# A change to a kernel

A Trainium2 kernel in Tile. Each change is traced through the code before it is run; then its result is given, and at the end why.

## The inputs

From the reference program:

~~~python
D_MODEL = 1024
BATCH = 1
SEQ = 512
DEPTH = 1
N_MEM = 256
GDN_HEADS = 8
GDN_DK = 128
GDN_DV = 128
GDN_KW = GDN_HEADS * GDN_DK
GDN_VW = GDN_HEADS * GDN_DV
SHORT_CONV = 4
CHUNK = 64
CONV_CH = D_MODEL
CONV_WIDTH = 31
XATTN_HEADS = 4
XATTN_HD = D_MODEL // XATTN_HEADS
D_FF = 2816
QKV_W = 2 * GDN_KW + GDN_VW
IN_SIZES = (QKV_W, GDN_VW, GDN_HEADS, GDN_HEADS, 2 * CONV_CH, 2 * D_MODEL)
IN_WIDTH = QKV_W + GDN_VW + 2 * GDN_HEADS + 2 * CONV_CH + 2 * D_MODEL
DN_ALPHA = (2 * DEPTH) ** 0.25
DN_BETA = (8 * DEPTH) ** -0.25
LN_EPS = 1e-5
RMS_EPS = 1e-6
_first_inputs = first_inputs
_narrow_inputs = first_inputs
HEAD_DIM = 64
RET_HEADS = 8
NSA_HEADS = 8
NSA_KV_HEADS = 2
NSA_GROUP = NSA_HEADS // NSA_KV_HEADS
D_RET = RET_HEADS * HEAD_DIM
D_NSA = NSA_HEADS * HEAD_DIM
D_MIX = D_RET + D_NSA
D_KV = NSA_KV_HEADS * HEAD_DIM
N_BRANCH = 3
RET_CHUNK = 128
ROPE_THETA = 10000.0
CMP_BLOCK = 32
CMP_STRIDE = 16
CMP_HIDDEN = 256
SLC_BLOCK = 64
SLC_TOPK = 16
EPS = 1e-6
def setup_inputs(seed=0):
    out = dict(first_inputs(seed))
    for name, value in second_inputs(seed + 1).items():
        if name != "x":
            out[name + "_2"] = value
    for name, value in third_inputs(seed + 2).items():
        if name != "x":
            out[name + "_3"] = value
    return out
def setup_inputs(seed=0):
    import zlib
    import numpy as np
    out = dict(_drawn_inputs(seed))
    spreads = {}
    factors = {'b_gate_3': 8.0}
    for name, (base, spread) in spreads.items():
        noise = np.random.default_rng([zlib.crc32(name.encode()), seed]).standard_normal(out[name].shape)
        drawn = base * np.exp(spread * noise) if base else spread * noise
        out[name] = __import__('jax').numpy.asarray(drawn.astype(out[name].dtype))
    for name, factor in factors.items():
        out[name] = (out[name] * factor).astype(out[name].dtype)
    return out
~~~

## The kernel

This version passes the check below. Parts that the changes do not touch are left out, as marked.

~~~python
import math
from contextlib import ExitStack
import numpy as np
import concourse.bass as bass
import concourse.tile as tile
from concourse import mybir
from concourse._compat import with_exitstack
FT = mybir.dt.float32
FR = mybir.dt.float32r
AF = mybir.ActivationFunctionType
OP = mybir.AluOpType
AX = mybir.AxisListType
PSUM = bass.MemoryType.PSUM
DRAM = bass.MemoryType.DRAM
T = 512
D = 1024
FF = 2816
ALPHA = 2.0 ** 0.25
LN_EPS = 1e-5
RMS_EPS = 1e-6
NEG = -1e30
MARKS = None
CONV_LATER = 150
NA_FROM = (0, 8, 24, 32)
NA_KIND = (2, 1, 1, 0)
def shape_constants():
# ... lines 27 to 48 left out
    rope = np.concatenate([c, c, -s, s], 1).reshape(4, 128, 128).transpose(1, 0, 2)
# ... lines 50 to 53 left out
    cr, sr, cc, sc = (np.asarray(v, f32) for v in (np.cos(ar), np.sin(ar), np.cos(ac), np.sin(ac)))
    axial = np.concatenate([cr, cr, cc, cc, -sr, sr, -sc, sc], 1).reshape(4, 128, 64).transpose(1, 0, 2)
    win = np.zeros((128, 3, 32), f32)
    for kind, w in enumerate((3, 1, 0)):
# ... lines 58 to 60 left out
        win[:, kind] = np.tile(np.where((kc >= start) & (kc < start + 16), 0.0, NEG), (8, 1))
# ... lines 62 to 75 left out
    def __init__(self, make, per=2):
        self.make, self.per, self.tiles = make, per, {}
    def pair(self, i):
        if i not in self.tiles:
            self.tiles[i] = (self.make(), self.make())
        return self.tiles[i]
    def hi(self, k):
        return self.pair(k // self.per)[0][:, k % self.per]
    def lo(self, k):
        return self.pair(k // self.per)[1][:, k % self.per]
@with_exitstack
def kernel_body(ctx: ExitStack, tc: tile.TileContext, a: dict, out: bass.AP, upto=99):
    nc = tc.nc
    V, A, G, PE, S = nc.vector, nc.scalar, nc.gpsimd, nc.tensor, nc.sync
    n_names = [0]
    def nm(x):
        n_names[0] += 1
        return f"{x}{n_names[0]}"
    cpool = ctx.enter_context(tc.tile_pool(name="cpool", bufs=1))
    xpool = ctx.enter_context(tc.tile_pool(name="xpool", bufs=4))
    ypool = ctx.enter_context(tc.tile_pool(name="ypool", bufs=7))
    dpool = ctx.enter_context(tc.tile_pool(name="dpool", bufs=1, space=DRAM))
    wpool = ctx.enter_context(tc.tile_pool(name="wpool", bufs=1))
    now = {"lo": V, ("sb", "wr"): (wpool, 2), ("sb", "wh"): (wpool, 4), ("sb", "wl"): (wpool, 4)}
    class room:
        def __init__(self, **tags):
            self.tags = tags
        def __enter__(self):
            self.stack = ExitStack()
            pool = self.stack.enter_context(tc.tile_pool(name=nm("sb"), bufs=1, reuse_waits="tile"))
            self.before = {t: now.get(("sb", t)) for t in self.tags}
            now.update({("sb", t): (pool, n) for t, n in self.tags.items()})
            return self
        def __exit__(self, *e):
            self.stack.close()
            now.update({("sb", t): v for t, v in self.before.items()})
    pspool = ctx.enter_context(tc.tile_pool(name="pspool", bufs=1, space=PSUM))
    turns = {}
    def banks(**tags):
        turns.clear()
        at = 0
        for t, n in tags.items():
            turns[t] = [at, n, 0]
            at += n
        assert at <= 8
    def work(tag, shape, dt=FT):
        pool, n = now["sb", tag]
        return pool.tile(list(shape), dt, tag=tag, name=nm(tag), bufs=n)
    def slot(dt=FR, shape=(128, 2, T), tag="m"):
        return work(tag, shape, dt)
    def xslot():
        return xpool.tile([128, 4, T], FR, tag="x", name=nm("x"))
    def t2(shape=(128, T), dt=FT):
        return work("t2", shape, dt)
    def t1(shape=(128, 128), dt=FT):
        return ypool.tile(list(shape), dt, tag="t1", name=nm("t1"))
    def tiny(shape, tag="tiny"):
        return ypool.tile(list(shape), FT, tag=tag, name=nm(tag), bufs=24 if tag == "tiny" else 6)
    def bank(shape=(128, T), tag="pj"):
        turn = turns[tag]
        i = turn[0] + turn[2] % turn[1]
        turn[2] += 1
        return pspool.tile(list(shape), FT, tag=f"bank{i}", name=nm("mm"), bufs=1)
    def tbank(shape=(128, 4, 128)):
        return bank(shape, "tp")
    pe_ns = [0.0]
    def mm(o, lhsT, rhs, start=True, stop=True):
        pe_ns[0] += 300.0
        PE.matmul(o, lhsT, rhs, start=start, stop=stop)
    def mm3(o, lh, rh, start, stop):
        pe_ns[0] += 650.0
        PE.matmul(o, lh[1], rh[0], start=start, stop=False)
        PE.matmul(o, lh[0], rh[1], start=False, stop=False)
        PE.matmul(o, lh[0], rh[0], start=False, stop=stop)
    def run(*gens):
        for g in gens:
            for _ in g:
                pass
    def seq(*gens):
        for g in gens:
            yield from g
    def interleave(*weighted):
        live = [[g, w, 0.0] for g, w in weighted]
        while live:
            it = min(live, key=lambda e: e[2] / e[1])
            before = pe_ns[0]
            try:
                next(it[0])
            except StopIteration:
                live.remove(it)
                continue
            it[2] += pe_ns[0] - before + 50.0
            yield
    ident = cpool.tile([128, 128], FT, name="ident")
    S.dma_start(ident, a["k_squares"][:, 0])
    nhalf = cpool.tile([128, 8], FT, name="nhalf")
    V.memset(nhalf, -0.5)
    cols = {}
    def columns(rows):
        r = t1()
        V.memset(r, 0.0)
        at = 0
# ... lines 178 to 184 left out
        c = cpool.tile([128, 128], FT, name=nm("cols"))
# ... lines 186 to 188 left out
    def rows128(name):
        return a[name].rearrange("o (r p) -> (o r) p", p=128)
    def bcast_row(name, n):
        t = cpool.tile([128, n], FT, name=nm("row"))
        ap = a[name]
        S.dma_start(t, bass.AP(tensor=ap.tensor, offset=ap.offset, ap=[[0, 128], [1, n]]))
        return t
    def wide_row(name):
        t = slot(FT, (128, D))
        ap = a[name]
        S.dma_start(t, bass.AP(tensor=ap.tensor, offset=ap.offset, ap=[[0, 128], [1, D]]))
        return t
    def dram_w(name):
        ap = a[name]
        return ap.rearrange("o r c -> (o r) c") if len(ap.shape) == 3 else ap
    def split(src, hi, lo, eng=None):
        A.copy(hi, src)
        (eng or V).tensor_sub(lo, src, hi.bitcast(FT))
    def wload(src, k0, kn, c0, cn, eng=None):
        n = kn * cn
        raw, hi, lo = work("wr", (128, 1024)), work("wh", (128, 1024), FR), work("wl", (128, 1024), FR)
        rv, hv, lv = (t[:, :n].rearrange("p (k c) -> p k c", k=kn) for t in (raw, hi, lo))
        S.dma_start(rv, src[k0 * 128:(k0 + kn) * 128, c0:c0 + cn].rearrange("(k p) c -> p k c", p=128))
        split(raw[:, :n], hi[:, :n], lo[:, :n], eng or now["lo"])
        return hv, lv
    def new_act():
        return Act(slot)
    def to_act(x, act, tt, kk):
        p = tbank()
        for j in range(4):
            PE.transpose(p[:, j], x[:, (4 * kk + j) * 128:(4 * kk + j + 1) * 128], ident)
        h, l = (t[:, :, tt * 128:(tt + 1) * 128] for t in act.pair(kk))
        split(p, h, l)
    def inv_sqrt(o, x, scale, eps, n):
        V.tensor_scalar(o, x, scale, eps, OP.mult, OP.add)
        G.tensor_tensor(o, o, nhalf[:, :n], OP.pow)
    def layer_norm_rows(y, st, g, b, done):
        mv = tiny((128, 2), "mv")
        V.bn_aggr(mv, st)
        r = tiny((128, 1), "lr")
        inv_sqrt(r, mv[:, 1:2], 1.0, LN_EPS, 1)
        for i in range(2):
            yh, gh, bh = (t[:, i * 512:(i + 1) * 512] for t in (y, g, b))
            V.scalar_tensor_tensor(yh, yh, mv[:, 0:1], gh, OP.subtract, OP.mult)
            V.scalar_tensor_tensor(yh, yh, r, bh, OP.mult, OP.add)
            done(i)
    def feature_proj(src, c0, nf, act, nk, consume, tag="pj", group=2):
        f = 0
        while f < nf:
# ... lines 238 to 253 left out
    def by_halves(jobs, act):
        ws = []
        for src, c0, banks in jobs:
            n = len(banks)
            ws.append([wload(src, k0, 8 // n, c0, n * 128, G) for k0 in range(0, 8, 8 // n)])
        for hf in range(2):
            ts_ = slice(hf * 256, (hf + 1) * 256)
            for (src, c0, banks), w in zip(jobs, ws):
# ... lines 262 to 268 left out
                yield
    def token_proj(src, c0, cn, act, nk, consume, tail=0):
        ps = [bank() for _ in range(4)]
        per = max(1, min(nk, 1024 // cn))
        chunks = [(k0, min(per, nk - k0)) for k0 in range(0, nk, per)]
        held = []
        def part(tt, k0, kn, h, l):
            ts_ = slice(tt * 128, (tt + 1) * 128)
            for k in range(kn):
                kk = k0 + k
                mm3(ps[tt][:, :cn], (act.hi(kk)[:, ts_], act.lo(kk)[:, ts_]), (h[:, k], l[:, k]),
                    kk == 0, kk == nk - 1)
# ... lines 281 to 288 left out
        for tt in range(4):
# ... lines 290 to 294 left out
    def residual(rows):
        ys = []
        for tt in range(4):
            y = slot(FT, (128, D))
            S.dma_start(y, rows[tt])
            ys.append(y)
        return ys
    def block_out(act, nk, src, ys, alpha, norm, key, dest=None, tail=3):
# ... lines 303 to 309 left out
        def first(tt, p):
            yh = ys[tt][:, :512]
            V.scalar_tensor_tensor(yh, yh, alpha, p, OP.mult, OP.add)
            if norm is not None:
                sts.append(tiny((128, 2, 6), "st"))
                V.bn_stats(sts[tt][:, 0], yh)
        def second(tt, p):
# ... lines 317 to 322 left out
            else:
                rows = dpool.tile([128, D], FT, name=nm("xd"))
                x_dram.setdefault(key, []).append(rows)
            plain = dest is None and key != "b1_4"
            def done(i):
                cs = slice(i * 512, (i + 1) * 512)
                A.dma_start(rows[:, cs], y[:, cs])
                if plain:
                    to_act(y, new, tt, i)
# ... lines 332 to 344 left out
        yield from token_proj(src, 512, 512, act, nk, second, tail=tail)
    def rms_rows(y):
        junk = slot(FT, (128, D))
        ss = tiny((128, 1))
        A.activation(junk, y, AF.Square, accum_out=ss)
        r = tiny((128, 1))
        inv_sqrt(r, ss, 1.0 / D, RMS_EPS, 1)
        return r
# ... lines 353 to 387 left out
        def part(c0):
            def consume(tt, p):
                y = ys[tt][:, c0:c0 + 512]
                V.scalar_tensor_tensor(y, y, ALPHA, p, OP.mult, OP.add)
            return consume
# ... lines 393 to 397 left out
    def load_x():
        act = Act(xslot, 4)
        acts["x"] = act
        xr = a["x"].rearrange("o t d -> (o t) d")
        for tt in range(4):
            y = slot(FT, (128, D))
            S.dma_start(y, xr[tt * 128:(tt + 1) * 128])
            to_act(y, act, tt, 0)
            to_act(y, act, tt, 1)
            x_dram.setdefault("x", []).append(xr[tt * 128:(tt + 1) * 128])
            yield
    KC = {}
    def setup_columns():
# ... lines 411 to 427 left out
        c = cpool.tile([128, 4], FT, name="c4")
# ... lines 429 to 433 left out
    def tap31(j, c):
        i = j * 8 + c
        return cols[f"taps{i // 124}"][:, i % 124:i % 124 + 1]
# ... lines 437 to 464 left out
        for tt in range(4):
# ... lines 466 to 504 left out
        pt = tbank()
        for tt in range(4):
            PE.transpose(pt[:, tt, :16], ab[:16, tt * 128:(tt + 1) * 128], ident[:16, :16])
        small = work("gsmall", (128, 12, 32))
        def sm(i):
            return small[:, i].rearrange("p (c h) -> p c h", c=4)
# ... lines 511 to 530 left out
        pc = tbank((128, T))
# ... lines 532 to 541 left out
    def four(x, h):
        return x[:, :, h:h + 1].to_broadcast([128, 4, 128])
    def gdn_start():
        ps = {i: bank() for i in (1, 0, 2)}
        gd["pre", 0] = ps
        yield from by_halves([(dram_w("w_in"), i * 1024, [ps[i]]) for i in (1, 0, 2)], acts["b1_1"])
# ... lines 548 to 562 left out
            def tap(j):
                c = j * 24 + i * 8 + h
                return cols["q4"][:, c:c + 1]
# ... lines 566 to 594 left out
    def gdn_head(h):
# ... lines 596 to 606 left out
        at = work("at", (128, 4, 128))
# ... lines 608 to 619 left out
        def b4(m):
            return m[:, None, :].to_broadcast([128, 4, 128])
# ... lines 622 to 676 left out
        s_ = t2((128, 4, 128))
        A.activation(s_, o, AF.Square)
        r = tiny((128, 4))
        V.reduce_sum(r, s_, axis=AX.X)
# ... lines 681 to 698 left out
        yield
    def gate_proj(key, wname, c0, act, bias, tag="m", bt="pj", group=2):
        w = dram_w(wname)
        tiles = []
        gd[key] = tiles
        def consume(f, p):
            if f % 2 == 0:
                tiles.append(slot(FT, tag=tag))
            b = 0.0 if bias is None else bias[:, f:f + 1]
            A.activation(tiles[f // 2][:, f % 2], p, AF.Sigmoid, bias=b)
        yield from feature_proj(w, c0, 8, act, 8, consume, bt, group)
    def split_o():
        act = new_act()
        gd["oact"] = act
        for f in range(8):
            split(gd[f // 2][:, f % 2], act.hi(f), act.lo(f))
            if f % 2:
                yield
    def gated(key, w, act, nk, bias, tag="pj"):
        w = dram_w(w)
        for f in range(8):
# ... lines 720 to 728 left out
            yield f
    def merge(ykey, ka, kb, wb, actb, nk, bias, tag):
        act = Act(lambda: slot(tag=tag))
        acts[ykey] = act
        for f in gated(kb, wb, actb, nk, bias):
            u = t2()
            G.tensor_tensor(u, gd[ka][f // 2][:, f % 2], gd[kb][f // 2][:, f % 2], OP.add)
            split(u, act.hi(f), act.lo(f))
            yield
    xa = {}
    def mem_kv():
# ... lines 740 to 742 left out
        for tt in range(2):
# ... lines 744 to 776 left out
        xa["k"], xa["v"] = kT, v
    def soft(ps, P_, gate=None):
        m = tiny((128, 1))
        V.reduce_max(m, ps, axis=AX.X, negate=True)
        s_ = tiny((128, 1))
        A.activation(P_, ps, AF.Exp, bias=m, scale=1.0, accum_out=s_)
        r = tiny((128, 1))
        V.reciprocal(r, s_)
        if gate is not None:
            V.tensor_mul(r, r, gate)
        V.tensor_scalar(P_, P_, r, None, OP.mult)
# ... lines 788 to 791 left out
        def consume(f, p):
            if f % 2 == 0:
                qt.append(slot(FT))
            A.activation(qt[f // 2][:, f % 2], p, AF.Copy, scale=1.0 / 16)
# ... lines 796 to 800 left out
    def cross_attention():
# ... lines 802 to 804 left out
        def head(h):
            po = [bank(), bank()]
            for tt in range(4):
# ... lines 808 to 811 left out
                P_ = t2()
# ... lines 813 to 828 left out
    n2 = {}
    W2 = {"rq": 0, "rk": 512, "rv": 1024, "rg": 1536, "nq": 2048, "ng": 2560, "ck": 3072, "cv": 3200, "sk": 3328,
          "gl": 3840}
    def head_rms(p, nh):
        s_ = work("sq", (128, 8, 64))
        nh = 4 if nh == (2, 2) else nh
        o = s_[:, :nh]
        if nh == 4:
            o = o.rearrange("p (b g) d -> p b g d", b=2)
        A.activation(o, p, AF.Square)
        r = tiny((128, 8), "hr")
        V.reduce_sum(r[:, :nh], s_[:, :nh], axis=AX.X)
        inv_sqrt(r[:, :nh], r[:, :nh], 1.0 / 64, RMS_EPS, nh)
        return r
    def scaled_split(p, col, hi, lo):
        A.activation(hi, p, AF.Copy, scale=col)
        V.scalar_tensor_tensor(lo, p, col, hi.bitcast(FT), OP.mult, OP.subtract)
    def nsa_keys():
        w = dram_w("w_in_2")
        act = acts["b1_4"]
        n2["kh"], n2["kl"] = work("kk", (128, 2, 2, T), FR), work("kk", (128, 2, 2, T), FR)
        n2["v"] = work("nv", (128, 2, 4, 128))
        def consume(tt, p):
            pv = p.rearrange("p (b x g d) -> p b x g d", b=2, x=2, g=2)
            sqk = tbank()
            kk = work("o", (128, 2, 2, 128))
            r = head_rms(pv[:, :, 0], (2, 2))
            for b in range(2):
                for u in range(2):
                    V.tensor_tensor(kk[:, b, :, u * 64:(u + 1) * 64], pv[:, b, 0],
                                    r[:, 2 * b:2 * b + 2, None].to_broadcast([128, 2, 64]), OP.mult)
                A.copy(n2["v"][:, b, tt], pv[:, b, 1].rearrange("p g d -> p (g d)"))
                for g in range(2):
                    PE.transpose(sqk[:, 2 * b + g], kk[:, b, g], ident)
            ts_ = slice(tt * 128, (tt + 1) * 128)
            for b in range(2):
                scaled_split(sqk[:, 2 * b:2 * b + 2], cols["ksn" if b == 0 else "kwn"],
                             n2["kh"][:, b, :, ts_], n2["kl"][:, b, :, ts_])
        yield from token_proj(w, W2["sk"], 512, act, 8, consume)
    def nsa_queries():
        w = dram_w("w_in_2")
        act = acts["b1_4"]
        n2["q"] = work("nq", (128, 8, T), FR)
        col = cols["qn2"]
        def consume(tt, p):
            ts_ = slice(tt * 128, (tt + 1) * 128)
            pv = p.rearrange("p (h d) -> p h d", h=8)
            r = head_rms(pv, 8)
            q = work("o", (128, 8, 64))
            V.tensor_tensor(q, pv, r[:, :, None].to_broadcast([128, 8, 64]), OP.mult)
            pt = tbank()
            for j in range(4):
                PE.transpose(pt[:, j], q[:, 2 * j:2 * j + 2].rearrange("p u d -> p (u d)"), ident)
            qs = n2["q"].rearrange("p (j u) t -> p j u t", u=2)
            for u in range(2):
                ps, os_ = slice(u * 64, u * 64 + 64), slice(64 - u * 64, 128 - u * 64)
                A.activation(qs[ps, :, u, ts_], pt[ps], AF.Copy, scale=col[ps])
                V.scalar_tensor_tensor(qs[os_, :, u, ts_], pt[ps], col[ps], qs[ps, :, u, ts_].bitcast(FT),
                                       OP.mult, OP.subtract)
        yield from token_proj(w, W2["nq"], 512, act, 8, consume, tail=4)
    def nsa_gates():
        w = dram_w("w_in_2")
        act = acts["b1_4"]
        h, l = wload(w, 0, 8, W2["gl"], 24)
        p = bank(tag="tp")
        for k in range(8):
            mm3(p[:24], (h[:, k], l[:, k]), (act.hi(k), act.lo(k)), k == 0, k == 7)
        s_ = work("o", (128, T))
        A.activation(s_[:24], p[:24], AF.Sigmoid, bias=cols["bg2"][:24])
        pt = tbank()
        for tt in range(4):
            PE.transpose(pt[:, tt, :24], s_[:24, tt * 128:(tt + 1) * 128], ident[:24, :24])
        g = cpool.tile([128, 4, 24], FT, name="nsag")
        A.copy(g, pt[:, :, :24])
        rv = cpool.tile([128, 1], FT, name="rowok")
        S.dma_start(rv, a["k_rowok"])
        V.tensor_scalar(g[:, 0, :8], g[:, 0, :8], rv, None, OP.mult)
        n2["gate"] = g
        yield
    def compress():
        w = dram_w("w_in_2")
        act = acts["b1_4"]
        for i, nmx in enumerate(("k", "v")):
# ... lines 912 to 916 left out
            PE.transpose(pp[:, :16], pr[:16], ident[:16, :16])
            A.copy(pos, pp[:, :16])
            ff, fl, fh = work("cf", (128, 16, 64)), work("cf", (128, 16, 64), FR), work("cf", (128, 16, 64), FR)
            V.memset(ff.rearrange("p l (g n) -> p l g n", g=2)[:, :, :, 31:32], 0.0)
            def consume(f, p):
                for g in range(2):
                    for par in range(2):
                        ps_ = slice(par * 64, (par + 1) * 64)
                        src = p[g * 64:(g + 1) * 64, par:par + 1]
                        view = bass.AP(tensor=src.tensor, offset=src.offset,
                                       ap=[list(src.ap[0]), [2, 16], [16, 31]])
                        V.tensor_tensor(ff[ps_, :, g * 32:g * 32 + 31], view,
                                        pos[ps_, :, None].to_broadcast([64, 16, 31]), OP.add)
            yield from feature_proj(w, W2["ck"] + i * 128, 1, act, 8, consume, "tp", 1)
            split(ff, fh, fl)
            yield
            w1 = a[f"cmp_w1_{nmx}_2"].rearrange("o r c -> (o r) c")
            p = bank((128, T), "tp")
            for k0 in range(0, 16, 4):
                h, l = wload(w1, k0, 4, 0, 256)
                for k in range(4):
                    kk = k0 + k
                    mm3(p[:64, :256], (fh[:, kk], fl[:, kk]), (h[:, k], l[:, k]), kk == 0, kk == 15)
                yield
            hid = work("hid", (128, 256))
            A.activation(hid[:64, :256], p[:64, :256], AF.Silu)
            pt = tbank()
            for j in range(2):
                PE.transpose(pt[:, j, :64], hid[:64, j * 128:(j + 1) * 128], ident[:64, :64])
            hT = t1((128, 2, 64))
            A.copy(hT, pt[:, :2, :64])
            w2 = t1((128, 2, 64))
            S.dma_start(w2, a[f"cmp_w2_{nmx}_2"].rearrange("o (k p) c -> p (o k) c", p=128))
            yield
# ... lines 951 to 953 left out
            if nmx == "k":
# ... lines 955 to 965 left out
                kch, kcl = cpool.tile([128, 64], FR, name="kch"), cpool.tile([128, 64], FR, name="kcl")
                scaled_split(pt[:, 0, :64], cols["kcn2"], kch, kcl)
                n2["kc"] = kch, kcl
            else:
                vc = cpool.tile([128, 128], FT, name="vc")
                V.memset(vc, 0.0)
                for u in range(2):
                    us = slice(u * 64, (u + 1) * 64)
                    A.copy(vc[us, us], p[:64, :64])
                n2["vc"] = vc
            yield
    def nsa_attention():
        cm = work("cm", (128, 4, 2, 64))
        S.dma_start(cm, a["k_cmp"])
        mask = work("mask", (128, T))
        V.memset(mask[:, :384], 0.0)
        V.tensor_copy(mask[:, 384:], cneg)
        pos_ = {}
        def compressed(j, tt):
            g, ts_ = j // 2, slice(tt * 128, (tt + 1) * 128)
            p = bank((128, 2, 64), "sc")
            for hp in range(2):
                for x in (1, 0):
                    mm(p[:, hp], n2["q"][:, 2 * j + hp, ts_], n2["kc"][x], x == 1, x == 0)
            P_ = work("pc", (128, 2, 64))
            m, s_ = tiny((128, 2), "cmx"), tiny((128, 2), "csm")
            V.tensor_tensor(P_, p, cm[:, tt, g][:, None].to_broadcast([128, 2, 64]), OP.add)
            V.reduce_max(m, P_, axis=AX.X, negate=True)
            for hp in range(2):
                A.activation(P_[:, hp], P_[:, hp], AF.Exp, bias=m[:, hp:hp + 1], scale=1.0, accum_out=s_[:, hp:hp + 1])
            V.reciprocal(s_, s_)
            V.tensor_mul(s_, s_, n2["gate"][:, tt, 2 * j:2 * j + 2])
            V.tensor_tensor(P_, P_, s_[:, :, None].to_broadcast([128, 2, 64]), OP.mult)
            yield
            p = bank((128, 4, 128), "tp")
            PE.transpose(p[:, 0], P_.rearrange("p u n -> p (u n)"), ident)
            pt = work("pct", (128, 128))
            V.tensor_copy(pt, p[:, 0])
            yield
            pos_[j, tt] = bank((128, 128), "po")
            mm(pos_[j, tt], n2["vc"], pt, True, False)
            yield
        def near(j, tt):
            g, ts_, nk = j // 2, slice(tt * 128, (tt + 1) * 128), (tt + 1) * 128
            Ps = []
            for hp in range(2):
                h = 2 * j + hp
                p = bank((128, 2, 256), "sc")
                for b in range(2):
                    mm(p[:, b], n2["q"][:, h, ts_], n2["kl"][:, b, g, :256], True, False)
                    mm(p[:, b], n2["q"][:, h, ts_], n2["kh"][:, b, g, :256], False, True)
                pv = p[:, :, nk - 128:nk]
                V.tensor_tensor(pv, pv, cneg[:, None].to_broadcast([128, 2, 128]), OP.add)
                m, s_ = tiny((128, 2), "nmx"), tiny((128, 2), "nsm")
                V.reduce_max(m, p[:, :, :nk], axis=AX.X, negate=True)
                P_ = work("P", (128, 2, 256))
                for b in range(2):
                    A.activation(P_[:, b, :nk], p[:, b, :nk], AF.Exp, bias=m[:, b:b + 1], scale=1.0,
                                 accum_out=s_[:, b:b + 1])
                V.reciprocal(s_, s_)
                V.tensor_mul(s_, s_, n2["gate"][:, tt].rearrange("p (b h) -> p b h", b=3)[:, 1:, h])
                V.tensor_tensor(P_[:, :, :nk], P_[:, :, :nk], s_[:, :, None].to_broadcast([128, 2, nk]), OP.mult)
                Ps.append(P_)
                yield
            pts = []
            for hp in range(2):
                p = bank((128, 2, 2, 128), "tp")
                for b in range(2):
                    for kt in range(tt + 1):
                        PE.transpose(p[:, b, kt], Ps[hp][:, b, kt * 128:(kt + 1) * 128], ident)
                pt = work("PT", (128, 2, 2, 128))
                A.copy(pt[:, :, :tt + 1], p[:, :, :tt + 1])
                pts.append(pt)
                yield
            for b in range(2):
                for kt in range(tt + 1):
                    for hp in range(2):
                        mm(pos_[j, tt][hp * 64:(hp + 1) * 64], n2["v"][:, b, kt, g * 64:(g + 1) * 64],
                           pts[hp][:, b, kt], False, b == 1 and kt == tt)
            yield
        def far(j, tt, b):
            g, ts_, nk = j // 2, slice(tt * 128, (tt + 1) * 128), (tt + 1) * 128
            s_ = tiny((128, 2), "fsm")
            Ps = []
            for hp in range(2):
                h = 2 * j + hp
                p = bank((128, T), "sc")
                mm(p[:, :nk], n2["q"][:, h, ts_], n2["kl"][:, b, g, :nk], True, False)
                mm(p[:, :nk], n2["q"][:, h, ts_], n2["kh"][:, b, g, :nk], False, True)
                m = tiny((128, 1), "fmx")
                P_ = work("P", (128, T))
                V.tensor_tensor_reduce(P_[:, :nk], p[:, :nk], mask[:, T - nk:], -1.0, 3e38, OP.add, OP.min, m)
                A.activation(P_[:, :nk], P_[:, :nk], AF.Exp, bias=m, scale=-1.0, accum_out=s_[:, hp:hp + 1])
                Ps.append(P_)
                yield
            V.reciprocal(s_, s_)
            V.tensor_mul(s_, s_, n2["gate"][:, tt, (b + 1) * 8 + 2 * j:(b + 1) * 8 + 2 * j + 2])
            pts = []
            for hp in range(2):
                V.tensor_scalar(Ps[hp][:, :nk], Ps[hp][:, :nk], s_[:, hp:hp + 1], None, OP.mult)
                p = bank((128, 4, 128), "tp")
                for kt in range(tt + 1):
                    PE.transpose(p[:, kt], Ps[hp][:, kt * 128:(kt + 1) * 128], ident)
                pt = work("PT", (128, 4, 128))
                A.copy(pt[:, :tt + 1], p[:, :tt + 1])
                pts.append(pt)
                yield
            for kt in range(tt + 1):
                for hp in range(2):
                    mm(pos_[j, tt][hp * 64:(hp + 1) * 64], n2["v"][:, b, kt, g * 64:(g + 1) * 64], pts[hp][:, kt],
                       False, b == 1 and kt == tt)
            yield
        def closed(j, tt):
            ts_ = slice(tt * 128, (tt + 1) * 128)
            while n2["ng", "done"] <= j:
                yield
            u = work("u", (128, 128))
            V.tensor_mul(u, pos_[j, tt], n2["ng"][j // 2][:, j % 2, ts_])
            split(u, n2["act2"].hi(j)[:, ts_], n2["act2"].lo(j)[:, ts_])
            yield
        units = []
        for j in range(4):
            for tt in range(4):
                parts = [compressed(j, tt)]
                parts += [near(j, tt)] if tt < 2 else [far(j, tt, b) for b in range(2)]
                units += parts[:-1] + [seq(parts[-1], closed(j, tt))]
        yield from overlapped(units, 3)
    def overlapped(units, depth):
        live = []
        units = list(units)
        while units or live:
            while units and len(live) < depth:
                live.append(units.pop(0))
            for u in list(live):
                try:
                    next(u)
                except StopIteration:
                    live.remove(u)
                    continue
                yield
    def ret_qk(key, c0):
        w = dram_w("w_in_2")
        act = acts["b1_4"]
        n2[key] = [slot(FT, tag="r") for _ in range(2)]
        def consume(tt, p):
            pv = p.rearrange("p (h u d) -> p h u d", h=8, u=2)
            o, s_ = work("o", (128, 8, 2, 32)), work("s", (128, 8, 2, 32))
            tab = n2["rope"][:, tt].rearrange("p (x u d) -> p x u d", x=2, u=2)
            V.tensor_tensor(o, pv, tab[:, 0][:, None].to_broadcast([128, 8, 2, 32]), OP.mult)
            for u in range(2):
                V.tensor_tensor(s_[:, :, u], pv[:, :, 1 - u],
                                tab[:, 1, u][:, None, :].to_broadcast([128, 8, 32]), OP.mult)
            G.tensor_tensor(o, o, s_, OP.add)
            pt = tbank()
            of = o.rearrange("p h u d -> p (h u d)")
            for j in range(4):
                PE.transpose(pt[:, j], of[:, j * 128:(j + 1) * 128], ident)
            for j in range(2):
                A.copy(n2[key][j][:, :, tt * 128:(tt + 1) * 128], pt[:, 2 * j:2 * j + 2])
        yield from token_proj(w, c0, 512, act, 8, consume)
    def ret_v():
        w = dram_w("w_in_2")
        n2["rv"] = [slot(FT, tag="r") for _ in range(2)]
        def consume(tt, p):
            A.copy(n2["rv"][tt // 2][:, tt % 2], p)
        yield from token_proj(w, W2["rv"], 512, acts["b1_4"], 8, consume)
    def silu_proj(key, c0, tag, group=2):
        w = dram_w("w_in_2")
        tiles = []
        n2[key], n2[key, "done"] = tiles, 0
        def consume(f, p):
            n2[key, "done"] = f + 1
            if f % 2 == 0:
                tiles.append(slot(FT, tag=tag))
            A.activation(tiles[f // 2][:, f % 2], p, AF.Silu)
        yield from feature_proj(w, c0, 4, acts["b1_4"], 8, consume, group=group)
    def ret_pair(j):
        po = bank(tag="po")
        q, k = n2["rq"][j // 2][:, j % 2], n2["rk"][j // 2][:, j % 2]
        decs = []
        for hp in range(2):
            dec = work("dec", (128, T))
            S.dma_start(dec, a["k_decay"][2 * j + hp])
            decs.append(dec)
        for st in range(4):
            n = T - st * 128
            ats = []
            for hp in range(2):
                hs = slice(hp * 64, (hp + 1) * 64)
                p = bank((128, T), "sc")
                mm(p[:, :n], k[hs, st * 128:(st + 1) * 128], q[hs, st * 128:])
                at = work("at", (128, T))
                V.tensor_tensor(at[:, :n], p[:, :n], decs[hp][:, :n], OP.mult)
                ats.append(at)
                yield
            for hp in range(2):
                h = 2 * j + hp
                mm(po[hp * 64:(hp + 1) * 64, st * 128:], n2["rv"][st // 2][:, st % 2, h * 64:(h + 1) * 64],
                   ats[hp][:, :n], st == 0, st == 3)
            yield
        of = work("of", (128, T))
        A.copy(of, po)
        p = bank((128, 4, 2, 64), "rt")
        for tt in range(4):
            PE.transpose(p[:, tt].rearrange("p u d -> p (u d)"), of[:, tt * 128:(tt + 1) * 128], ident)
        p8 = p.rearrange("p t u d -> p (t u) d")
        r = head_rms(p8, 8)
        on = work("on", (128, 8, 64))
        V.tensor_tensor(on, p8, r[:, :, None].to_broadcast([128, 8, 64]), OP.mult)
        yield
        p = bank((128, 4, 128), "rt")
        for tt in range(4):
            PE.transpose(p[:, tt], on[:, 2 * tt:2 * tt + 2].rearrange("p u d -> p (u d)"), ident)
        while n2["rg", "done"] <= j:
            yield
        u = work("of", (128, T))
        V.scalar_tensor_tensor(u, p.rearrange("p a b -> p (a b)"), cols["retn"][:, j:j + 1],
                               n2["rg"][j // 2][:, j % 2], OP.mult, OP.mult)
        split(u, n2["act"].hi(j), n2["act"].lo(j))
        yield
    n3 = {}
    def na_q():
        qs = n3["q"] = work("nq", (128, 8, T), FR)
        def consume(f, p):
            for u in range(2):
                ps, os_ = slice(u * 64, u * 64 + 64), slice(64 - u * 64, 128 - u * 64)
                for w in range(4):
                    src = p[ps].rearrange("p (r w c) -> p w r c", r=8, w=4)[:, w]
                    hi, lo = (qs[x, 2 * f + u, w * 128:(w + 1) * 128].rearrange("p (r c) -> p r c", r=8)
                              for x in (ps, os_))
                    A.activation(hi, src, AF.Copy, scale=0.125)
                    V.scalar_tensor_tensor(lo, src, 0.125, hi.bitcast(FT), OP.mult, OP.subtract)
        yield from feature_proj(dram_w("w_in_3"), 0, 4, acts["b2"], 8, consume)
    def na_k():
        kh, kl = work("nkh", (128, 8, T), FR), work("nkl", (128, 4, T), FR)
        n3["k"] = kh, kl
        def consume(f, p):
            for u in range(2):
                ps, os_ = slice(u * 64, u * 64 + 64), slice(64 - u * 64, 128 - u * 64)
                A.copy(kh[ps, 2 * f + u], p[ps])
                V.tensor_sub(kl[ps, f], p[ps], kh[ps, 2 * f + u].bitcast(FT))
                A.copy(kh[os_, 2 * f + u], p[ps])
        yield from feature_proj(dram_w("w_in_3"), 512, 4, acts["b2"], 8, consume)
# ... lines 1209 to 1225 left out
    NA_STEP, NA_ROW, NA_HEAD = 528, 16 * 527, 8 * 16 * 527
    def rpb_tables():
        rows = dpool.tile([120, 64], FT, name="rpbrows")
        scr = dpool.tile([8 * NA_HEAD], FT, name="rpbscr")
# ... lines 1230 to 1240 left out
    def pair_attention(j, tt, scores, v, act, soft_one):
        ts_ = slice(tt * 128, (tt + 1) * 128)
        s_ = tiny((128, 2), "fsm")
        Ps, pts = [], []
        for hp in range(2):
            p = bank((128, T), "sc")
            scores(p, j, hp, ts_)
            P_ = work("P", (128, T))
# ... lines 1249 to 1252 left out
        for hp in range(2):
# ... lines 1254 to 1261 left out
        po = bank((128, 128), "po")
        for kt in range(4):
# ... lines 1264 to 1267 left out
    def na_attention():
# ... lines 1269 to 1272 left out
        def opened(j):
            for hp in range(2):
                h = 2 * j + hp
                tab = work("tab", (128, 3, 8, 32))
                src = n3["scr"][0:1]
                for kind in range(3):
                    S.dma_start(tab[:, kind], bass.AP(tensor=src.tensor, offset=src.offset + h * NA_HEAD + 15 + 8 * kind,
                                                      ap=[[NA_STEP - 1, 128], [64, 8], [1, 32]]))
                    G.tensor_tensor(tab[:, kind], tab[:, kind], win[:, kind, None, :].to_broadcast([128, 8, 32]), OP.add)
                tabs[h] = tab
            yield
        def unit(j, w):
            p = bank((128, 2, 256), "sc")
            P_ = work("P", (128, 2, 256))
# ... lines 1287 to 1315 left out
        units = []
# ... lines 1317 to 1354 left out
    def rope32(o, x, tt, nh):
        tab = n3["ax"][:, tt].rearrange("p (x g u d) -> p x g u d", x=2, g=2, u=2)
        xv = x.rearrange("p h (g u d) -> p h g u d", g=2, u=2)
        ov = o.rearrange("p h (g u d) -> p h g u d", g=2, u=2)
        s_ = work("rp", (128, 8, 2, 2, 8))
        for g in range(2):
            V.tensor_tensor(ov[:, :, g], xv[:, :, g], tab[:, 0, g][:, None].to_broadcast([128, nh, 2, 8]), OP.mult)
            for u in range(2):
                V.tensor_tensor(s_[:, :nh, g, u], xv[:, :, g, 1 - u],
                                tab[:, 1, g, u][:, None].to_broadcast([128, nh, 8]), OP.mult)
        V.tensor_tensor(o, o, s_[:, :nh].rearrange("p h g u d -> p h (g u d)"), OP.add)
# ... lines 1366 to 1375 left out
        for tt in range(4):
# ... lines 1377 to 1407 left out
    def mla_attention():
        def scores(p, j, hp, ts_):
            mm(p, n3["mq"][:96, 2 * j + hp, ts_], n3["mk"][:96, 2 * j + hp])
        def soft_one(P_, p, j, hp, tt, s_):
            m = tiny((128, 1), "fmx")
            V.reduce_max(m, p, axis=AX.X, negate=True)
            A.activation(P_, p, AF.Exp, bias=m, scale=1.0, accum_out=s_)
        def v(kt, h):
            return n3["mv"][:, kt, h]
        yield from overlapped([pair_attention(j, tt, scores, v, n3["ml"], soft_one)
                               for j in range(4) for tt in range(4)], 2)
    def mark(label):
        if MARKS is not None:
            MARKS.append((label, n_names[0]))
    def wide():
        banks(pj=5, tp=3)
    def ffn_room():
        return room(h=12, m=8, t2=4)
    mark("ffn1")
    wide()
    with ffn_room():
# ... lines 1429 to 1434 left out
        cneg = cpool.tile([128, 128], FT, name="cneg")
# ... lines 1436 to 1439 left out
    with ExitStack() as outer:
        outer.enter_context(room(ma=12))
        mark("gdn")
        with room(kq=3, vk=3, mc=2, yx=2, at=2, pad=2, sg=1, xr=3, sq=2, t2=4, sqc=1, gsmall=1):
# ... lines 1444 to 1460 left out
        with room(m=12, t2=5):
            run(gate_proj("gcx", "w_in", 7184, acts["b1_1"], None))
            run(split_o())
            run(gated("ga", "w_gdn_out", gd["oact"], 8, None))
            run(conv_norm())
            run(merge("y1", "ga", "gcx", "w_conv_out", cv["act"], 8, cols["bco"], "ma"))
            mark("mixout")
            run(block_out(acts["y1"], 8, dram_w("w_mix_out"), residual(x_dram["b1_1"]), ALPHA, ("ln2_g", "ln2_b"), "b1_2",
                          out if upto == 2 else None))
    if upto == 2:
        return
    mark("xa")
    with room(m=20, t2=8):
        run(cross_queries(), mem_kv(), cross_attention())
        mark("xo")
        run(block_out(acts["xo"], 8, dram_w("w_xo"), residual(x_dram["b1_2"]), ALPHA, ("ln3_g", "ln3_b"), "b1_3",
                      out if upto == 3 else None))
    if upto == 3:
        return
    mark("ffn2")
    with ffn_room():
        run(ffn(acts["b1_3"], "ffn2_wg", 0, "ffn2_wu", 0, "ffn2_wd", 0.5, x_dram["b1_3"], ("ln4_g", "ln4_b"), "b1_4",
                out if upto == 4 else None))
    if upto == 4:
        return
    mark("nsa1")
    with room(ra=4, g=2, kk=2, nq=1, nv=1):
        n2["act"] = Act(lambda: slot(tag="ra"))
        with room(r=6, sq=2):
            with room(o=2, s=2, hid=1, cf=3, rope=1):
                rt = work("rope", (128, 4, 128))
                S.dma_start(rt, a["k_rope"])
                n2["rope"] = rt
                run(interleave((seq(nsa_queries(), nsa_keys(), ret_qk("rq", W2["rq"]), ret_qk("rk", W2["rk"]), ret_v()), 1.0),
                               (seq(nsa_gates(), compress()), 0.4)))
            banks(pj=1, sc=3, po=2, rt=2)
            with room(dec=4, at=4, of=2, on=2):
                mark("nsa1b")
                n2["rg", "done"] = 0
                run(interleave((seq(*[ret_pair(j) for j in range(4)]), 1.0),
                               (silu_proj("rg", W2["rg"], "g", 1), 1.0)))
        mark("nsa2")
        with room(rb=4):
            n2["act2"] = Act(lambda: slot(tag="rb"))
            banks(pj=1, po=2, sc=3, tp=2)
            with room(n=2, cm=1, mask=1, P=6, PT=6, pc=1, pct=2, u=2):
                n2["ng", "done"] = 0
                run(interleave((silu_proj("ng", W2["ng"], "n", 1), 1.0), (nsa_attention(), 2.0)))
            mark("out2")
            both = Act(None)
            both.tiles = {i: (n2["act"] if i < 2 else n2["act2"]).pair(i % 2) for i in range(4)}
            wide()
            with room(m=8):
                run(block_out(both, 8, dram_w("w_out_2"), residual(x_dram["b1_4"]), 1.0, None, "b2",
                              out if upto == 5 else None))
    if upto == 5:
        return
    mark("na1")
    with ExitStack() as outer:
        outer.enter_context(room(g=4, m=7, ax=1, kpe=1))
        with room(nq=1, nkh=1, nkl=1, nv=1):
            with room(sq=2, nl=2, rp=2, vf=2):
                rpb_tables()
                run(mla_latents(), na_q(), na_k(), na_v())
            mark("na2")
            n3["na"] = new_act()
            banks(pj=1, po=2, sc=3, tp=2)
            with room(tab=3, P=3, PT=3, win=1):
                run(interleave((na_attention(), 1.0),
                               (gate_proj("g3a", "w_in_3", 1952, acts["b2"], cols["bg3"][:, 0:8], "g", group=1), 0.8)))
        mark("mla1")
        outer.enter_context(room(ml=4))
        with room(mq=1, mk=1, mv=1):
            banks(pj=4, tp=3, gp=1)
# ... lines 1535 to 1544 left out
        with room(y3=8, t2=2, m=6):
# ... lines 1546 to 1555 left out
_INS = [
# ... lines 1557 to 1564 left out
def kernel(**inputs):
# ... lines 1566 to 1572 left out
    for name, v in arrays.items():
        aps[name] = nc.dram_tensor(f"in_{name}", v.shape, mybir.dt.from_np(v.dtype), kind="ExternalInput").ap()
    out = nc.dram_tensor("out_0", (T, D), FT, kind="ExternalOutput").ap()
# ... lines 1576 to 1580 left out
~~~

## The check

Each version is built for the chip and then run in the instruction-level simulator with its race detector on. The run must end, and the outputs must be finite and agree with the reference within bounds. A version can fail by a data race, a semaphore race, a deadlock, NaN or inf, wrong values, a read of memory that it has not written, or a refusal by the build. The simulator fills memory that was never written with NaN and refuses most reads of bytes that still belong to an earlier tile. Tile gives a tile its slot at its first write; tiles of one tag take their slots in the order in which the code first writes them, while other ready work may be reordered; a deadlock over slots is found when the kernel is built. The race detector takes semaphore waits and drains, with what follows from them, as order. Queue order serves between TensorE's matmuls and transposes, except in the row-tile case below; on another engine it does not order a compute instruction's write after an earlier compute instruction's read, whatever the distance. It also counts as data races, when nothing orders them, two engines on one PSUM bank and 32-partition quadrant, reads included; two matmuls from different row tiles of one tiling mode into one bank and quadrant; and two Pool instructions in which different Q7 cores both read or both write the same 16 partitions, the cores being counted from each operand's start partition. A wait on an engine's compute instruction covers its earlier compute instructions. Most reads of SBUF or PSUM bytes last written under another tensor's name are refused, padding included.

## Change 1, to the kernel above

~~~diff
--- before.py
+++ after.py
@@ -893,7 +893,7 @@
         p = bank(tag="tp")
         for k in range(8):
             mm3(p[:24], (h[:, k], l[:, k]), (act.hi(k), act.lo(k)), k == 0, k == 7)
-        s_ = work("o", (128, T))
+        s_ = work("sq", (128, T))
         A.activation(s_[:24], p[:24], AF.Sigmoid, bias=cols["bg2"][:24])
         pt = tbank()
         for tt in range(4):
@@ -938,7 +938,7 @@
                     kk = k0 + k
                     mm3(p[:64, :256], (fh[:, kk], fl[:, kk]), (h[:, k], l[:, k]), kk == 0, kk == 15)
                 yield
-            hid = work("hid", (128, 256))
+            hid = work("sq", (128, T))
             A.activation(hid[:64, :256], p[:64, :256], AF.Silu)
             pt = tbank()
             for j in range(2):
@@ -1062,7 +1062,7 @@
             V.tensor_mul(s_, s_, n2["gate"][:, tt, (b + 1) * 8 + 2 * j:(b + 1) * 8 + 2 * j + 2])
             pts = []
             for hp in range(2):
-                V.tensor_scalar(Ps[hp][:, :nk], Ps[hp][:, :nk], s_[:, hp:hp + 1], None, OP.mult)
+                G.tensor_tensor(Ps[hp][:, :nk], Ps[hp][:, :nk], s_[:, hp:hp + 1].to_broadcast([128, nk]), OP.mult)
                 p = bank((128, 4, 128), "tp")
                 for kt in range(tt + 1):
                     PE.transpose(p[:, kt], Ps[hp][:, kt * 128:(kt + 1) * 128], ident)
@@ -1077,8 +1077,6 @@
             yield
         def closed(j, tt):
             ts_ = slice(tt * 128, (tt + 1) * 128)
-            while n2["ng", "done"] <= j:
-                yield
             u = work("u", (128, 128))
             V.tensor_mul(u, pos_[j, tt], n2["ng"][j // 2][:, j % 2, ts_])
             split(u, n2["act2"].hi(j)[:, ts_], n2["act2"].lo(j)[:, ts_])
@@ -1170,7 +1168,7 @@
             PE.transpose(p[:, tt].rearrange("p u d -> p (u d)"), of[:, tt * 128:(tt + 1) * 128], ident)
         p8 = p.rearrange("p t u d -> p (t u) d")
         r = head_rms(p8, 8)
-        on = work("on", (128, 8, 64))
+        on = work("of", (128, 8, 64))
         V.tensor_tensor(on, p8, r[:, :, None].to_broadcast([128, 8, 64]), OP.mult)
         yield
         p = bank((128, 4, 128), "rt")
@@ -1484,28 +1482,27 @@
     if upto == 4:
         return
     mark("nsa1")
-    with room(ra=4, g=2, kk=2, nq=1, nv=1):
+    with room(ra=4, g=4, kk=2, nq=1, nv=1):
         n2["act"] = Act(lambda: slot(tag="ra"))
         with room(r=6, sq=2):
-            with room(o=2, s=2, hid=1, cf=3, rope=1):
+            with room(o=2, s=2, rope=1):
                 rt = work("rope", (128, 4, 128))
                 S.dma_start(rt, a["k_rope"])
                 n2["rope"] = rt
-                run(interleave((seq(nsa_queries(), nsa_keys(), ret_qk("rq", W2["rq"]), ret_qk("rk", W2["rk"]), ret_v()), 1.0),
-                               (seq(nsa_gates(), compress()), 0.4)))
-            banks(pj=1, sc=3, po=2, rt=2)
-            with room(dec=4, at=4, of=2, on=2):
-                mark("nsa1b")
+                run(nsa_queries(), nsa_keys(), ret_qk("rq", W2["rq"]), ret_qk("rk", W2["rk"]), ret_v())
+            mark("nsa1b")
+            banks(pj=1, tp=1, sc=2, po=2, rt=2)
+            with room(dec=2, at=3, of=3, cf=3):
                 n2["rg", "done"] = 0
-                run(interleave((seq(*[ret_pair(j) for j in range(4)]), 1.0),
-                               (silu_proj("rg", W2["rg"], "g", 1), 1.0)))
+                run(interleave((overlapped([ret_pair(j) for j in range(4)], 2), 1.0),
+                               (silu_proj("rg", W2["rg"], "g", 1), 1.0),
+                               (seq(nsa_gates(), compress(), silu_proj("ng", W2["ng"], "g", 1)), 1.5)))
         mark("nsa2")
         with room(rb=4):
             n2["act2"] = Act(lambda: slot(tag="rb"))
-            banks(pj=1, po=2, sc=3, tp=2)
-            with room(n=2, cm=1, mask=1, P=6, PT=6, pc=1, pct=2, u=2):
-                n2["ng", "done"] = 0
-                run(interleave((silu_proj("ng", W2["ng"], "n", 1), 1.0), (nsa_attention(), 2.0)))
+            banks(po=2, sc=4, tp=2)
+            with room(cm=1, mask=1, P=7, PT=7, pc=2, pct=2, u=2):
+                run(nsa_attention())
             mark("out2")
             both = Act(None)
             both.tiles = {i: (n2["act"] if i < 2 else n2["act2"]).pair(i % 2) for i in range(4)}
~~~

### Trace

1. The hunks, in order.
- H1: `s_` in `nsa_gates` moves from tag `o` to tag `sq`, shape (128, 512) fp32.
- H2: `hid` in `compress` moves from tag `hid` (128, 256) to tag `sq` (128, 512).
- H3: in `far`, the scaling of `Ps[hp][:, :nk]` moves from a VectorE `tensor_scalar` to a GpSimd `tensor_tensor` with `s_` broadcast.
- H4: `closed` loses the trace-time loop on `n2["ng", "done"]`.
- H5: `on` in `ret_pair` moves to tag `of`.
- H6: `g` goes 2 to 4. `nsa_gates`, `compress` and the `ng` projection move into phase nsa1b. Banks there become `pj=1, tp=1, sc=2, po=2, rt=2`, the room becomes `dec=2, at=3, of=3, cf=3`, and `ret_pair` runs through `overlapped(..., 2)`. Phase nsa2 gets banks `po=2, sc=4, tp=2` and `P=7, PT=7, pc=2`.

2. H6, trace order of `overlapped([ret_pair(0..3)], 2)`. `live = [rp0, rp1]`, and each round calls `next` on rp0, then on rp1.
- Round 1, rp0: `po = bank(tag="po")`, then `dec = work("dec", ...)` twice (D0, D1, each written by `S.dma_start`), then st=0, hp=0: `mm(p[:, :n], ...)` and `V.tensor_tensor(at[:, :n], p[:, :n], decs[0][:, :n])` into A0; yield.
- Round 1, rp1: D2, D3 are written by DMA, then A1 is written from D2.
- Round 2: rp0 writes A2 from D1 (st=0, hp=1); rp1 writes A3 from D3.
- Round 3: rp0's `mm(po[...])` read A0 and A2; rp1's read A1 and A3.
- Round 4: rp0, st=1, writes A4 from D0.

3. Tag `dec` with 2 slots. Can D2 get a slot? D0 and D1 are first written first and take both. D0 is read at st=0,1,2,3 of rp0 with hp=0, D1 likewise with hp=1, since `decs` is built once before `for st in range(4)`. D2 therefore waits until rp0's reads at st=3 are done: D0's last reader is the write of rp0's `at` tile at st=3, hp=0. In the passing code `dec=4` with `seq` had at most the pair in use plus the next pair loading. Now two pairs are in use together, four tiles on two slots.

4. Can rp0 run ahead to st=3 while rp1 stands still? Other ready work may be reordered, so the question is what ties rp0's later steps to rp1. The `at` tiles share one tag and are first written in code order: A0 (rp0), A1 (rp1), A2 (rp0), A3 (rp1), A4 (rp0), and so on. Counting four tiles per `st`, rp0's hp=0 tiles are A0, A4, A8, A12, and its hp=1 tiles A2, A6, A10, A14.
- A1's first write reads `decs[0]` of rp1, which is D2.
- D2's DMA needs D0 or D1 released: D0 after the write of A12, D1 after the write of A14.
- A2, and so A12 and A14, are first written after A1.
The cycle is A1 → D2 → release of D0 → A12 → A1. No tile of the interleaved generators uses `dec` or `at`, so they change nothing in it.

5. A second tie, through PSUM. `bank` hands out tags by `turn[0] + turn[2] % turn[1]`; with `pj=1, tp=1, sc=2`, `sc` is bank2 and bank3, each `bufs=1`. In this phase only `ret_pair` draws on `sc`. The calls alternate rp0, rp1, so rp0 always gets bank2 and rp1 bank3. The two units are not coupled here: rp1's first score tile holds bank3 until A1 is written, which blocks only rp1. `po` gives rp0 bank4 and rp1 bank5. The banks add nothing; the cycle of step 4 rests on `dec` and `at` alone.

6. Tag `at` with 3 slots, taken as if `dec` were large enough. A0, A1, A2 fill the slots, A3 needs one. A0 is released by rp0's `mm(po[0:64, ...], ..., ats[0])`, traced in round 3, after A3's write. That matmul needs only A0 and `rv`, so reordering can bring it forward; on TensorE rp1's score matmul for A3 waits for bank3, freed by A1's write. This one is tight but resolvable, and is not the first fault.

7. H5, tag `of` with 3 slots. Trace order: of0, of1, on0, on1, u0, u1. on1 needs a slot: of0 is released after its four `PE.transpose(..., of[:, ...])`, which are traced before on0. u0 needs of1 released, also earlier. The size 8·64·4 = 2048 B equals 512·4. The `rt` banks: rp0's first `p` gets bank6, rp1's bank7, rp0's second bank6 again after `on` has read `p8`. No cycle at this place.

8. H1 and H2, tag `sq` with 2 slots, still open from `room(r=6, sq=2)`. All tiles are 2048 B per partition. `s_[:24]` is written by the Sigmoid and read as `s_[:24, ...]` by four transposes with no yield between; `hid[:64, :256]` is written and read within the same bounds before the yield. `head_rms` also finishes with its tile inside one step. Only written regions are read. The single `tp` bank: `p` is read by the activation before `pt = tbank()` is first written, so one bank serves in the printed lines. `compress` lines 912 to 916 and 951 to 965 and part of `feature_proj` are left out; tags used there cannot be checked.

9. H4. `silu_proj("ng", ...)` now completes inside the nsa1b `run`, before `nsa_attention` is traced, so `n2["ng"]` holds both tiles when `closed` indexes `j // 2`. They sit in tag `g`, 4 slots for two `rg` and two `ng` tiles, in the outer room that stays open. `silu_proj` sets `n2[key, "done"]` itself. The removed loop was a trace-time ordering only and carried no semaphore wait.

10. H3. Both operands are in SBUF (`work("P")`, `tiny`), as the Trainium skill's "GPSIMD Engine Reference" demands of that engine, which has no PSUM access. All operands start at partition 0 over 128 partitions, so each Q7 core keeps to its own 16 partitions in both hp instructions. Reads by `PE.transpose` are ordered by Tile's semaphores.

11. Space. nsa1b, KiB per partition: outer room 16+16+16+16+4 = 68, `r`,`sq` 28, `dec` 4, `at` 6, `of` 6, `cf` 12, total 124. The passing first room held 60+28+`o` 4+`s` 4+`hid` 1+`cf` 12+`rope` 2 = 111, its nsa2 held 60+16+8+2+2+12+12+0.5+1+1 = 114.5. The new nsa2 is 68+16+2+2+14+14+1+1+1 = 119. The persistent pools are partly left out, so the total cannot be formed; an ffn room of 48+32+8 = 88 gives no higher bound. A space refusal is possible, not shown.

12. Weighing. The cycle of steps 3 and 4 follows from printed lines on every schedule: two `dec` slots, four tiles needed together, and the `at` order forbidding rp0 to finish first. It is found when the kernel is built, before any simulation. A space refusal from the 124 KiB phase, or a missing tag in unseen lines, is only possible and ranks below. The forecast is a deadlock over slots reported by the build.

Verdict before the run: it deadlocks (chance of passing: 4 in 100).

### Result

The version deadlocked.

~~~text
DeadlockException: Deadlock detected!
Tile dec2219_13359 (needed by I-13360, InstDMACopy from kernel.py::1146) is waiting for a slot of tag 'dec' of pool 'sb2202' (bufs=2); all of that tag's slots are held by dec2204_13276, dec2205_13278.
Tile mm2225_13371 (needed by I-13372, InstMatmult from kernel.py::144) is waiting for a slot of tag 'bank3' of pool 'pspool' (bufs=1); all of that tag's slots are held by mm2221_13363.
Tile mm2227_13379 (needed by I-13380, InstMatmult from kernel.py::144) is waiting for a slot of tag 'bank2' of pool 'pspool' (bufs=1); all of that tag's slots are held by mm2223_13367.
Tile wh2389_13978 (needed by I-13981, InstTensorCopy from kernel.py::205) is waiting for a slot of tag 'wh' of pool 'wpool' (bufs=4); all of that tag's slots are held by wh2337_13755, wh2356_13851, wh2365_13883, wh2370_13910.
Tile wr2402_14045 (needed by I-14048, InstDMACopy from kernel.py::211) is waiting for a slot of tag 'wr' of pool 'wpool' (bufs=2); all of that tag's slots are held by wr2388_13977, wr2397_14012.
If the tiles on a line above must be live at the same time, raise bufs= for their tag or give some of them another tag.
  line 1573, in kernel: with tile.TileContext(nc) as tc:
~~~

## Trying a fix

Steps 3 and 4 found this fault: dec2219 is rp1's D2, waiting in pool sb2202 with bufs=2 while rp0's D0 and D1, dec2204 and dec2205, hold both slots. Two overlapped `ret_pair` units need four, so `dec=2` is the line to mend.

~~~diff
--- before.py
+++ after.py
@@ -1493,5 +1493,5 @@
             mark("nsa1b")
             banks(pj=1, tp=1, sc=2, po=2, rt=2)
-            with room(dec=2, at=3, of=3, cf=3):
+            with room(dec=4, at=3, of=3, cf=3):
                 n2["rg", "done"] = 0
                 run(interleave((overlapped([ret_pair(j) for j in range(4)], 2), 1.0),
~~~

Four `dec` slots hold both pairs of two live units, and a third unit starts only once one pair's reads are traced. With `at=3`, A3 waits for A0, whose reader needs neither A3 nor rp1, so no cycle remains there. The room grows by 4 KiB, to 128 KiB in step 11's count; a space refusal is the main risk, then something in the left-out lines of `compress`. Chance of passing: 66 in 100.

The patched version was refused by the build.

~~~text
ValueError: Not enough space for pool "sb2202" with 32 kb per partition, max_allocated=0 in MemoryType.SB. There was 28.25 kb per partition left
  Pool allocated at kernel.py:105
  line 1574, in kernel: kernel_body(tc, aps, out)
~~~

### A second try, on top of the first

The run shows that the first try fell short: the slot deadlock is not reported, but the room it enlarged no longer fits. Pool sb2202 asks for `dec` 4·2 + `at` 3·2 + `of` 3·2 + `cf` 3·4 = 32 KiB, and 28.25 KiB is left, 3.75 KiB too little. Two slots of 2 KiB have to go. `of` needs two: `of` is read by its transposes before `on` is written in the same step, and `on` by its transposes before `u`. In the enclosing room, `sq` needs one in the printed lines: `head_rms`, `nsa_gates` and `hid` each end their reads before the next `sq` tile. Unlike a cut in `at`, neither cut leans on a reader traced later. The room then asks 30 KiB of 30.25.

~~~diff
--- before.py
+++ after.py
@@ -1485,5 +1485,5 @@
     with room(ra=4, g=4, kk=2, nq=1, nv=1):
         n2["act"] = Act(lambda: slot(tag="ra"))
-        with room(r=6, sq=2):
+        with room(r=6, sq=1):
             with room(o=2, s=2, rope=1):
                 rt = work("rope", (128, 4, 128))
@@ -1493,5 +1493,5 @@
             mark("nsa1b")
             banks(pj=1, tp=1, sc=2, po=2, rt=2)
-            with room(dec=4, at=3, of=3, cf=3):
+            with room(dec=4, at=3, of=2, cf=3):
                 n2["rg", "done"] = 0
                 run(interleave((overlapped([ret_pair(j) for j in range(4)], 2), 1.0),
~~~

The enclosing pool shrinks by 2 KiB and sb2202 to 30 KiB, which fits by 0.25 KiB. In code order on1 takes the slot that of1 has left while on0 stays live, so two `of` slots serve. The remaining risks are `at=3`, where A3 relies on A0's matmul being brought forward, a longer-lived `sq` tile in left-out lines of `compress`, and nsa2's room, whose 51 KiB beyond the outer 68 has not been reached by the build. Chance of passing: 66 in 100.

The patched version passed the check.

The run confirms that the deadlock is gone and that the cut rooms fit; it was not made on a chip. The patch cures the fault and keeps the overlap, giving up a spare slot each of `of` and `sq`. One correction to the second forecast: nsa2's room "has not been reached by the build", but change 1 failed on leaving `tile.TileContext`, after `kernel_body` had allocated that room. What left-out `compress` lines hold was a guess; the pass found no fault there.

## Why change 1 failed

The deciding rule is the check's: tiles of one tag are first written in the order in which the code writes them, so pair 0 could not finish ahead of pair 1 to free its `dec` slots. Before the change `seq` protected these lines: all `at` tiles of one pair preceded those of the next, and `dec=4` left room to load the next pair.

The likely reading of the other lines is that they follow from it: the score banks are freed by the blocked `at` writes, and the `wh` and `wr` tiles wait further downstream.

The first try met a second rule. A pool takes the sum of its tags' slots at once, and all open rooms share each partition. Raising one tag must be paid for by others when little is left, so slots were taken where the last reader of the tile that gives up its slot is traced before the write that takes it.

On a chip. The build stops while the instructions are being ordered, so no program exists and nothing reaches a chip.

The trace in hindsight. Step 4 decided it, with the count of step 3. Step 7 gives a false order for tag `of`: no `yield` stands between `of` and `on` in `ret_pair`, so the order is of0, on0, of1, on1, u0, u1. Its conclusion stands, and the patched version passed with two `of` slots. Step 11's doubt is settled by the runs: the 124 KiB phase of change 1 was allocated, since its deadlock was raised only on leaving the tile context, and four KiB more were refused. The pass bears out step 6's claim that three `at` slots serve two overlapped pairs, and step 5's that the two `sc` banks add no cycle. It also answers step 8's doubt about left-out lines for this check.

To carry over. When generators that ran in `seq` are overlapped, or a tag's `bufs` is cut, count for each tag the tiles that one unit holds at once, times the units live together. If they exceed the slots, check whether the write order of this or another shared tag keeps the readers that would free a slot from running first. Before raising `bufs`, add up the room and find which slots can pay for it.
